# A change to a kernel

A Trainium2 kernel in raw Bass. Each change is traced through the code before it is run; then its result is given, and at the end why.

## The inputs

From the reference program:

~~~python
D_MODEL = 1024
BATCH = 1
SEQ = 256
DEPTH = 2
PLE_DIM = 256
D_FF = 2816
LN_EPS = 1e-5
DEEPNORM_ALPHA = (2 * DEPTH) ** 0.25
DEEPNORM_BETA = (8 * DEPTH) ** -0.25
MACARON_W = 0.5
RW_HEADS = 8
RW_HEAD = 64
RW_WIDTH = RW_HEADS * RW_HEAD
RW_DECAY_LORA = 64
RW_AAA_LORA = 64
RW_GATE_LORA = 160
RW_GN_EPS = 1e-5 * RW_HEAD
GLA_HEADS = 4
GLA_DK = 64
GLA_DV = 128
GLA_GATE_LORA = 16
GLA_GATE_NORM = 16.0
GLA_CHUNK = 64
GDN_HEADS = 4
GDN_DK = 128
GDN_DV = 128
GDN_CONV = 4
GDN_CHUNK = 64
HEAD_NORM_EPS = 1e-6
L2_EPS = 1e-6
N_BRANCH = 3
BRANCH_WIDTH = 512
RW_SPLITS = (RW_WIDTH, RW_WIDTH, RW_WIDTH, RW_DECAY_LORA, RW_AAA_LORA, RW_GATE_LORA)
GLA_SPLITS = (GLA_HEADS * GLA_DK, GLA_HEADS * GLA_DK, GLA_HEADS * GLA_DV, GLA_GATE_LORA, GLA_HEADS * GLA_DV)
GDN_QKV = GDN_HEADS * (2 * GDN_DK + GDN_DV)
GDN_SPLITS = (GDN_QKV, GDN_HEADS, GDN_HEADS, GDN_HEADS * GDN_DV)
RW_IN = sum(RW_SPLITS)
D_IN = sum(GROUP_SPLITS)
GRID_W = 64
CTX_LEN = 256
N_MIXERS = 2
def setup_inputs(seed=0):
    out = dict(first_inputs(seed))
    for name, value in second_inputs(seed + 1).items():
        if name != "x":
            out[name + "_2"] = value
    return out
def setup_inputs(seed=0):
    import zlib
    import numpy as np
    out = dict(_drawn_inputs(seed))
    spreads = {}
    factors = {'rw_w2': 8.0,
     'rw_a0': 8.0,
     'rw_a2': 3.638,
     'rw_k_k': 8.0,
     'rw_k_a': 8.0,
     'rw_r_k': 3.361,
     'rw_gn_g': 8.0,
     'rw_gn_b': 8.0,
     'gla_gk_w2': 8.0,
     'gla_norm_g': 8.0,
     'gdn_a_log': 3.57,
     'gdn_norm_g': 8.0,
     'ctx_2': 2.802,
     'norm_mix_w_2': 3.761,
     'attn_q_norm_2': 8.0,
     'attn_k_norm_2': 8.0,
     'hgrn_out_norm_2': 6.819,
     'norm_ffn_w_2': 3.311}
    for name, (base, spread) in spreads.items():
        noise = np.random.default_rng([zlib.crc32(name.encode()), seed]).standard_normal(out[name].shape)
        drawn = base * np.exp(spread * noise) if base else spread * noise
        out[name] = jnp.asarray(drawn.astype(out[name].dtype))
    for name, factor in factors.items():
        out[name] = (out[name] * factor).astype(out[name].dtype)
    return out
~~~

## The kernel

This version passes the check below. Parts that the changes do not touch are left out, as marked.

~~~python
from contextlib import ExitStack
import numpy as np
import concourse.bass as bass
from concourse import mybir
F32 = mybir.dt.float32
U32 = mybir.dt.uint32
ACT = mybir.ActivationFunctionType
ALU = mybir.AluOpType
AX = mybir.AxisListType
P = 128
D = 1024
KT = D // P
SEQ = 256
CTX = 256
DEPTH = 2
# ... lines 16 to 19 left out
C = 64
LEVELS = [1, 2, 4, 8, 16, 32]
RING = 3
# ... lines 23 to 31 left out
        self.wait_ge, self.sem_inc = eng.wait_ge, eng.sem_inc
    def up(self, sem, n=1):
        self.raised[sem.name] = self.raised.get(sem.name, 0) + n
        return n
    def sent(self, sem):
        return self.raised[sem.name]
    def due(self, sem, n=1):
        self.seen[sem.name] = self.seen.get(sem.name, 0) + n
        return self.seen[sem.name]
class Banks:
    def __init__(self, banks, filled, freed):
        self.banks, self.filled, self.freed = banks, filled, freed
        self.opened = self.taken = 0
    def next_free(self):
        return self.opened + 1
    def free_bank(self):
        self.opened += 1
        return self.banks[(self.opened - 1) % len(self.banks)]
    def next_filled(self):
        return self.taken + 1
    def filled_bank(self):
        self.taken += 1
        return self.banks[(self.taken - 1) % len(self.banks)]
def constants():
    p, f = np.arange(P)[:, None], np.arange(P)[None, :]
    same = p // C == f // C
    row, col = p % C, np.arange(C)[None, :]
# ... lines 59 to 62 left out
    def pair(h, right, left):
# ... lines 64 to 73 left out
    at, cols, n = {}, [], 0
    for name, m in parts.items():
        at[name] = (n, m.shape[1])
# ... lines 77 to 82 left out
def two_blocks(nc, a, out):
    ctx = ExitStack()
    with ctx:
# ... lines 86 to 100 left out
        bk_tok_ready = sem("bk_tok_ready")
# ... lines 102 to 130 left out
        dve_bank_filled = sem("dve_bank_filled")
        dve_bank_freed = sem("dve_bank_freed")
        dve_step = sem("dve_step")
# ... lines 134 to 157 left out
        level_masked = sem("level_masked")
        level_product_ready = sem("level_product_ready")
# ... lines 160 to 208 left out
        solve_started = sem("solve_started")
        solved = sem("solved")
# ... lines 211 to 241 left out
        bank_all = ctx.enter_context(nc.psum_tensor("bank", [P, 8, 512], F32))
        psum = [bank_all[:, i] for i in range(8)]
        to_dve = Banks(psum[:4], dve_bank_filled, dve_bank_freed)
        to_act = Banks(psum[4:], act_bank_filled, act_bank_freed)
        ring = sb("ring", [P, RING, 8, 512])
        xtok = sb("xtok", [P, 2, D])
        ctok = sb("ctok", [P, 2, D])
# ... lines 249 to 255 left out
        identc, pick = const("identc"), const("pick")
        inclU, strictU, causal2, resets = const("inclU"), const("strictU"), const("causal2"), const("resets")
        lvlT = const("lvlT").rearrange("p (l i) -> p l i", l=len(LEVELS))
# ... lines 259 to 274 left out
        def at(off, *shape):
            n = int(np.prod(shape))
            assert off + n <= arena_cols, (off, shape, arena_cols)
            v = arena[:, off:off + n]
            if len(shape) == 2:
                v = v.rearrange("p (a b) -> p a b", a=shape[0])
            if len(shape) == 3:
                v = v.rearrange("p (a b c) -> p a b c", a=shape[0], b=shape[1])
            if len(shape) == 4:
                v = v.rearrange("p (a b c d) -> p a b c d", a=shape[0], b=shape[1], c=shape[2])
            return v
        block = ctx.enter_context(nc.Block())
# ... lines 287 to 294 left out
        def sp_program(eng):
            sp = Side(eng)
            blocks = [0]
            def load(*parts):
                n = blocks[0]
                eng.wait_ge(block_used, sp.due(block_used))
                for k0, c0, src in parts:
                    kk, w = src.shape[1], src.shape[2]
                    if k0 is None:
                        dst = ring[:, n % RING].rearrange("p k n -> p (k n)")[:, 0:kk * w].rearrange(
                            "p (k n) -> p k n", n=w)
                    else:
                        dst = ring[:, n % RING, k0:k0 + kk, c0:c0 + w]
                    eng.dma_start(dst, src).then_inc(block_landed[n % RING], 16)
# ... lines 309 to 373 left out
            def mm(self, o, lhsT, rhs, start=True, stop=True):
                return self.e.matmul(o, lhsT, rhs, start=start, stop=stop, skip_group_check=True)
# ... lines 376 to 381 left out
            def block(self, parts=1):
                n = self.blocks % RING
                self.landed[n] = self.landed.get(n, 0) + 16 * parts
                self.wait_ge(block_landed[n], self.landed[n])
                self.blocks += 1
                return ring[:, n]
# ... lines 388 to 395 left out
        def pe_turn_x(pe, tts, banks):
            for tt, src in tts:
                pe.wait_ge(x_ready, pe.due(x_ready))
                for q in range(2):
                    pe.wait_ge(banks[q].freed, banks[q].next_free())
                    bank = banks[q].free_bank()
                    for k in range(4):
                        kt = 4 * q + k
                        mm = pe.turn(bank[:, k * P:(k + 1) * P], src[:, kt * P:(kt + 1) * P])
                        if k == 3:
                            mm.then_inc(banks[q].filled, 1)
        def pe_T(pe, blk, banks, c0, widths, T=SEQ, x=None):
            x = xT if x is None else x
            per = 512 // T
            for g in range(0, len(widths), per):
                pe.wait_ge(banks.freed, banks.next_free())
                bank = banks.free_bank()
                mine = widths[g:g + per]
                for j, w in enumerate(mine):
                    for k in range(KT):
# ... lines 416 to 419 left out
                        if j == len(mine) - 1 and k == KT - 1:
                            mm.then_inc(banks.filled, 1)
                    c0 += w
        def pe_tok(pe, blk, banks, c0, w, lhs, tts=(0, 1), K=KT, start=True, last=True, opened=None):
            if opened is None:
                opened = []
                for _ in tts:
                    pe.wait_ge(banks.freed, banks.next_free())
                    opened.append(banks.free_bank())
            for tt, bank in zip(tts, opened):
                for k in range(K):
# ... lines 431 to 433 left out
                    if last and k == K - 1:
                        mm.then_inc(banks.filled, 1)
# ... lines 436 to 492 left out
        def pe_ffn7(pe, between, in_down=None):
# ... lines 494 to 500 left out
            for b in range(11):
                between(b)
                n = 11 * f + b
                chain, single, pair = psum[b % 2], psum[2], psum[3]
# ... lines 505 to 536 left out
            for half in range(2 * w.streams):
                s, h = half // 2, 2 * passes_before(f) + half
                banks = psum[0:4] if half % 2 else psum[4:8]
                if half < 2:
                    ring_ = to_dve if half else to_act
                    pe.wait_ge(ring_.freed, ring_.next_free() + 3)
# ... lines 543 to 577 left out
        def act_ffn7(act, between, in_down=None, between_streams=None):
# ... lines 579 to 586 left out
            for b in range(11):
                between(b)
                n = 11 * f + b
                chain, pair = psum[b % 2], psum[3]
# ... lines 591 to 602 left out
            for half in range(2 * w.streams):
# ... lines 604 to 608 left out
                banks = psum[0:4] if half % 2 else psum[4:8]
                act.wait_ge(down_products, 7 * h + 1)
                act.wait_ge(down_read, h)
                e.copy(w.kept[:, 0], banks[0][:, 0:256]).then_inc(down_kept, act.up(down_kept))
                act.wait_ge(down_kept, act.sent(down_kept))
                act.wait_ge(down_products, 7 * h + 4)
                e.copy(w.kept[:, 1], banks[3][:, 0:256]).then_inc(down_kept, act.up(down_kept))
# ... lines 616 to 642 left out
        def dve_ffn7(dve, apply, early_rows=None, in_down=None):
# ... lines 644 to 661 left out
            for b in range(11):
                n = 11 * f + b
                single, pair = psum[2], psum[3]
# ... lines 665 to 691 left out
            last = 2 * w.streams - 1
            for half in range(2 * w.streams):
# ... lines 694 to 696 left out
                banks = psum[0:4] if half % 2 else psum[4:8]
# ... lines 698 to 712 left out
                def add(out_, a_, b_, done=dve_step):
                    v.tensor_tensor(out_, a_, b_, ALU.add).then_inc(done, dve.up(done))
                    dve.wait_ge(done, dve.sent(done))
# ... lines 716 to 835 left out
        def act_ln_turn(act, l, n, tt, qs, between=None):
            for q in qs:
                act.wait_ge(to_act.filled, to_act.next_filled())
                bank = to_act.filled_bank()
                for k in range(4):
# ... lines 841 to 843 left out
                    done = to_act.freed if k == 3 else act_step
                    ins.then_inc(done, act.up(done))
                    act.wait_ge(done, act.sent(done))
# ... lines 847 to 852 left out
        def dve_ln_turn(dve, l, n, tt, q):
            dve.wait_ge(to_dve.filled, to_dve.next_filled())
            bank = to_dve.filled_bank()
            for k in range(4):
# ... lines 857 to 859 left out
                done = to_dve.freed if k == 3 else dve_step
                ins.then_inc(done, dve.up(done))
                dve.wait_ge(done, dve.sent(done))
# ... lines 863 to 931 left out
        def pool_mix(pool, l):
# ... lines 933 to 951 left out
            for j, n in enumerate(("rw_gn_g", "rw_gn_b")):
                by_parity = a[n][l:l + 1, :].rearrange("a (h r n) -> a h r n", r=2, n=64)
                for par, r_ in enumerate(CHUNKS):
                    e.dma_start(gnp[r_, j, 0:256].rearrange("p (h n) -> p h n", n=64),
                                by_parity[:, :, par].broadcast_to([C, 4, 64])).then_inc(mix_rows_landed, 16)
            for j, n in enumerate(("gla_norm_g", "gdn_norm_g")):
                e.dma_start(normg[:, j], a[n][l:l + 1, :].broadcast_to([P, P])).then_inc(mix_rows_landed, 16)
            for j, n in enumerate(("gdn_a_log", "gdn_dt_bias")):
# ... lines 960 to 975 left out
        PREP_END = w.o
        k_T = w(4, SEQ)
        eL = w(4, SEQ)
        bT = w(4, SEQ)
# ... lines 980 to 985 stand in the diff
        bonus = small[:, 40:56]
        m = Bump(WORK)
        M4 = m(8, 4, C)
        Am = m(8, C)
        Pm = m(8, C)
# ... lines 991 to 999 stand in the diff
            pe.wait_ge(to_dve.freed, to_dve.next_free())
            bank = to_dve.free_bank()
            mm = pe.turn(bank[:, 0:P], rows[:])
            mm.then_inc(to_dve.filled, 1)
# ... lines 1004 to 1013 left out
            for rows_ in (slice(0, 64), slice(64, 128)):
                for pair in range(2):
                    pe.wait_ge(to_act.freed, to_act.next_free())
                    bank = to_act.free_bank()
                    for j in range(2):
                        hp = 2 * pair + j
# ... lines 1020 to 1022 left out
            for tt in range(2):
                pe.wait_ge(to_act.freed, to_act.next_free())
                bank = to_act.free_bank()
                for c in range(2):
                    ct = slice(tt * P + 64 * c, tt * P + 64 * c + 64)
                    for lo, g2 in ((loT[:, 1, ct], g2a), (loT[0:32, 2, ct], g2b)):
                        for par, r_ in enumerate(CHUNKS):
# ... lines 1030 to 1070 left out
        def pe_tok_steps(pe, blk, bank, tt, k0, k1):
            for k in range(k0, k1):
                mm = pe.mm(bank[:], x_lhs(k, tt), blk[:, k], k == 0, k == KT - 1)
                if k == 0:
                    pe.release(mm)
                if k == KT - 1:
                    mm.then_inc(to_act.filled, 1)
# ... lines 1078 to 1081 left out
        def act_gate(act, half, tt, first=None, last=None):
            if half == tt == 0 if first is None else first:
                if act.gates:
                    act.wait_ge(gates_used, act.due(gates_used))
                act.gates += 1
            act.wait_ge(to_act.filled, to_act.next_filled())
            bank = to_act.filled_bank()
            act.e.activation(gate_at(tt, half), bank[:].rearrange("p (a b) -> p a b", a=2),
                             ACT.Sigmoid).then_inc(to_act.freed, act.up(to_act.freed))
            act.wait_ge(to_act.freed, act.sent(to_act.freed))
            if half == tt == 1 if last is None else last:
                act.sem_inc(gates_ready, act.up(gates_ready))
# ... lines 1094 to 1207 left out
        def act_mix(act, l):
# ... lines 1209 to 1220 left out
            for tt in range(2):
                act.wait_ge(to_act.filled, to_act.next_filled())
                bank = to_act.filled_bank()
                act.e.copy(gla_v[:, tt], bank[:]).then_inc(to_act.freed, act.up(to_act.freed))
# ... lines 1225 to 1250 left out
        def act_rwkv_inputs(act):
# ... lines 1252 to 1259 left out
            for dst, col, ready in ((sw, W0, sw_ready), (bT, A0, a_ready)):
                for pair in range(2):
                    act.wait_ge(to_act.filled, to_act.next_filled())
                    bank = to_act.filled_bank()
                    for j in range(2):
                        hp = 2 * pair + j
                        ins = act.e.activation(dst[:, hp], bank[:, j * SEQ:(j + 1) * SEQ], ACT.Sigmoid,
# ... lines 1267 to 1274 left out
            for tt in range(2):
                act.wait_ge(to_act.filled, to_act.next_filled())
                bank = to_act.filled_bank()
                act.e.copy(g_tok[:, tt], bank[:]).then_inc(to_act.freed, act.up(to_act.freed))
                act.wait_ge(to_act.freed, act.sent(to_act.freed))
            act.sem_inc(g_ready, act.up(g_ready))
        def act_rwkv_exps(act):
            act.wait_ge(L_ready, act.due(L_ready))
            act.e.activation(eiL[:], eL[:], ACT.Exp, scale=RWK_C).then_inc(act_step, act.up(act_step))
            act.wait_ge(act_step, act.sent(act_step))
            act.e.activation(eL[:], eL[:], ACT.Exp, scale=-RWK_C).then_inc(act_step, act.up(act_step))
            act.wait_ge(act_step, act.sent(act_step))
            act.e.activation(eLx[:], eLx[:], ACT.Exp, scale=-RWK_C).then_inc(expL_ready, act.up(expL_ready))
# ... lines 1288 to 1299 stand in the diff
                                   ones[other].unsqueeze(1).broadcast_to([C, 4, P]), ACT.Copy, scale=0.0)
            ins.then_inc(act_step, act.up(act_step))
            act.wait_ge(act_step, act.sent(act_step))
        def act_head_std(act):
            act.wait_ge(head_var_ready, act.due(head_var_ready))
# ... lines 1305 to 1307 left out
        def dve_rwkv(dve):
            v = nc.vector
            tiles = [(loT, 0, 12, P), (loT, 1, 13, P), (loT, 2, 14, 32)]
            for dst, t0 in ((r_T, 0), (k_T, 4), (vT, 8)):
                tiles += [(dst, j, t0 + j, P) for j in range(4)]
            groups = [tiles[0:2], tiles[2:3]] + [tiles[i:i + 2] for i in range(3, 15, 2)]
            for gi, group in enumerate(groups):
# ... lines 1315 to 1372 left out
            v.tensor_tensor(k_T[:], k_T[:], sq[:], ALU.mult).then_inc(dve_step, dve.up(dve_step))
            dve.wait_ge(dve_step, dve.sent(dve_step))
            v.tensor_tensor(bT[:], bT[:], sw[:], ALU.mult).then_inc(dve_step, dve.up(dve_step))
# ... lines 1376 to 1388 left out
            v.tensor_tensor(k_T[:], k_T[:], eiL[:], ALU.mult).then_inc(dve_step, dve.up(dve_step))
            dve.wait_ge(dve_step, dve.sent(dve_step))
            v.tensor_tensor(bT[:], bT[:], eiL[:], ALU.mult).then_inc(rwkv_T_ready, dve.up(rwkv_T_ready))
# ... lines 1392 to 1407 left out
                dve.wait_ge(to_dve.freed, dve.sent(to_dve.freed))
            dve.sem_inc(v_tok_ready, dve.up(v_tok_ready))
            dve.wait_ge(g_ready, dve.due(g_ready))
            for tt in range(2):
# ... lines 1412 to 1432 stand in the diff
                        bank = to_dve.filled_bank()
                        v.tensor_copy(dst, bank[:, 0:256]).then_inc(to_dve.freed, dve.up(to_dve.freed))
                        dve.wait_ge(to_dve.freed, dve.sent(to_dve.freed))
                        dve.sem_inc(ready, dve.up(ready))
                    if (tt, c) != (1, 1):
# ... lines 1438 to 1441 left out
                        added = bank[:, 0:256].rearrange("p (a n) -> p a n", a=4)
                        if tt == c == 0:
                            v.tensor_tensor(Hst[:], added, decay, ALU.mult).then_inc(to_dve.freed, dve.up(to_dve.freed))
                            dve.wait_ge(to_dve.freed, dve.sent(to_dve.freed))
                            dve.sem_inc(state_ready, dve.up(state_ready))
                        else:
                            v.tensor_tensor(Hst[:], added, Hst[:], ALU.add).then_inc(to_dve.freed, dve.up(to_dve.freed))
# ... lines 1449 to 1462 left out
                v.tensor_reduce(small[:, 8:16], y3, AX.X, ALU.add).then_inc(dve_step, dve.up(dve_step))
# ... lines 1464 to 1476 left out
                ins = (v.tensor_tensor(t3, v_tok[:, tt].rearrange("p (h n) -> p h n", h=8),
                                             bonus[:, 8 * tt:8 * tt + 8].unsqueeze(2).broadcast_to([P, 8, 64]), ALU.mult))
# ... lines 1479 to 1487 left out
        def dve_head_var(dve, y3, t3, heads, n, eps):
# ... lines 1489 to 1491 left out
            v.tensor_reduce(small[:, 16:16 + heads], t3, AX.X, ALU.add).then_inc(dve_step, dve.up(dve_step))
# ... lines 1493 to 1499 left out
        def dve_head_scale(dve, y3, heads, n):
            v = nc.vector
            dve.wait_ge(head_std_ready, dve.due(head_std_ready))
            v.reciprocal(small[:, 24:32], small[:, 24:32]).then_inc(dve_step, dve.up(dve_step))
            dve.wait_ge(dve_step, dve.sent(dve_step))
# ... lines 1505 to 1510 stand in the diff
            ins.then_inc(dve_step, dve.up(dve_step))
            dve.wait_ge(dve_step, dve.sent(dve_step))
            ins = v.tensor_tensor(U, U, identc.unsqueeze(1).broadcast_to([P, 4, C]), ALU.add)
            ins.then_inc(solve_started, dve.up(solve_started))
            dve.wait_ge(solve_started, dve.sent(solve_started))
        def dve_solve(dve, AT, Tm, Um, Am):
            v = nc.vector
            for b in range(2):
                dve.wait_ge(to_dve.filled, to_dve.next_filled())
                bank = to_dve.filled_bank()
                ins = v.tensor_copy(Tm[:, 4 * b:4 * b + 4], bank[:, 0:4 * C].rearrange("p (h n) -> p h n", h=4))
                ins.then_inc(to_dve.freed, dve.up(to_dve.freed))
                dve.wait_ge(to_dve.freed, dve.sent(to_dve.freed))
            def mask(l, b):
                v.tensor_tensor(Am[:, 4 * b:4 * b + 4], AT(b), lvlT[:, l:l + 1].broadcast_to([P, 4, C]),
                                ALU.mult).then_inc(level_masked, dve.up(level_masked))
            for b in range(2):
                mask(1, b)
            for l in range(1, len(LEVELS)):
                for b in range(2):
                    dve.wait_ge(to_dve.filled, to_dve.next_filled())
                    bank = to_dve.filled_bank()
                    parts = bank[:].rearrange("p (x h n) -> p x h n", x=2, h=4)
                    X = Tm[:, 4 * b:4 * b + 4]
                    if l < len(LEVELS) - 1:
                        v.tensor_tensor(X, parts[:, 0], X, ALU.add).then_inc(dve_step, dve.up(dve_step))
                        mask(l + 1, b)
                    X = Um[:, 4 * b:4 * b + 4]
                    v.tensor_tensor(X, parts[:, 1], X, ALU.add).then_inc(to_dve.freed, dve.up(to_dve.freed))
                dve.wait_ge(to_dve.freed, dve.sent(to_dve.freed))
            dve.sem_inc(solved, dve.up(solved))
        def act_solve(act, Pm):
            for l in range(1, len(LEVELS)):
                for b in range(2):
                    act.wait_ge(to_act.filled, to_act.next_filled())
                    bank = to_act.filled_bank()
                    ins = act.e.copy(Pm[:, 4 * b:4 * b + 4], bank[:, 0:4 * C].rearrange("p (h n) -> p h n", h=4))
                    ins.then_inc(to_act.freed, act.up(to_act.freed))
                    act.wait_ge(to_act.freed, act.sent(to_act.freed))
                    act.sem_inc(level_product_ready, act.up(level_product_ready))
        CHUNKS = (slice(0, C), slice(C, 2 * C))
        def pe_solve(pe, Tm, Um, Am, Pm):
            for b in range(2):
                pe.wait_ge(solve_started, pe.due(solve_started))
                pe.wait_ge(to_dve.freed, to_dve.next_free())
                bank = to_dve.free_bank()
                for h in range(4):
                    for r_ in CHUNKS:
                        mm = pe.mm(bank[r_, h * C:(h + 1) * C], Um[r_, 4 * b + h], identc[r_])
                mm.then_inc(to_dve.filled, 1)
            added = {}
            for l in range(1, len(LEVELS)):
                for b in range(2):
                    pe.wait_ge(level_masked, pe.due(level_masked))
                    pe.wait_ge(to_act.freed, to_act.next_free())
                    bank = to_act.free_bank()
                    for h in range(4):
                        for r_ in CHUNKS:
                            mm = pe.mm(bank[r_, h * C:(h + 1) * C], Am[r_, 4 * b + h], Tm[r_, 4 * b + h])
                    mm.then_inc(to_act.filled, 1)
                for b in range(2):
                    pe.wait_ge(level_product_ready, pe.due(level_product_ready))
                    if b in added:
                        pe.wait_ge(to_dve.freed, added[b])
                    pe.wait_ge(to_dve.freed, to_dve.next_free())
                    bank = to_dve.free_bank()
                    added[b] = to_dve.opened + len(to_dve.banks)
                    if l < len(LEVELS) - 1:
                        for h in range(4):
                            for r_ in CHUNKS:
                                pe.mm(bank[r_, h * C:(h + 1) * C], Um[r_, 4 * b + h], Pm[r_, 4 * b + h])
                    for h in range(4, 8):
                        for r_ in CHUNKS:
                            mm = pe.mm(bank[r_, h * C:(h + 1) * C], Pm[r_, 4 * b + h - 4], Um[r_, 4 * b + h - 4])
                    mm.then_inc(to_dve.filled, 1)
            pe.wait_ge(solved, pe.due(solved))
        def pe_rwkv(pe):
            def turn_heads(bank, src, tt):
                for c in range(2):
                    for hp in range(4):
                        o = 64 * (4 * c + hp)
                        for r_ in CHUNKS:
# ... lines 1593 to 1598 left out
            for n in range(4):
                for hp in range(4):
                    o = 2 * (4 * n + hp)
                    for r_ in CHUNKS:
# ... lines 1603 to 1608 left out
            gate = {}
            def open_gate():
                pe.wait_ge(to_act.freed, to_act.next_free())
                gate["bank"] = to_act.free_bank()
            gate["block"] = pe.block()
            open_gate()
            pe_tok_steps(pe, gate["block"], gate["bank"], 1, 0, 5)
            pe.wait_ge(rwkv_T_ready, pe.due(rwkv_T_ready))
            pe.wait_ge(v_tok_ready, pe.due(v_tok_ready))
            for tt in range(2):
                for src in (bT, k_T):
                    pe.wait_ge(to_dve.freed, to_dve.next_free())
# ... lines 1621 to 1630 stand in the diff
                        ct = slice(tt * P + 64 * c, tt * P + 64 * c + 64)
                        for x, src in enumerate((k_T, bT)):
                            o = (2 * c + x) * 2 * C
                            for r_ in CHUNKS:
                                mm = pe.mm(bank[r_, o:o + 2 * C], src[r_, hp, ct], AR[r_, :, hp, ct])
# ... lines 1636 to 1643 stand in the diff
                    late = tt or c
                    def values(hp):
                        return v_tok[:, tt, 64 * (4 * c + hp):64 * (4 * c + hp) + 64]
                    def free_bank():
                        pe.wait_ge(to_dve.freed, to_dve.next_free())
                        return to_dve.free_bank()
                    def by_head(bank, terms, first, last):
                        for hp in range(4):
                            for i, (x, y) in enumerate(terms(hp)):
                                for r_ in CHUNKS:
                                    mm = pe.mm(bank[r_, hp * 64:(hp + 1) * 64], x[r_], y[r_],
                                               first and hp == i == 0, last)
# ... lines 1656 to 1661 left out
                    mm = by_head(x_bank, lambda hp: [(M4[:, 2 * hp + c, 0], values(hp))], True, not late)
# ... lines 1663 to 1666 left out
                    pe_tok_steps(pe, gate["block"], gate["bank"], 0, 4 * c, 4 * c + 1)
# ... lines 1668 to 1670 left out
                    if state_bank is not None:
                        by_head(state_bank, lambda hp: [(tok(BKtok[:, 1], hp), values(hp))], True, False)
                    by_head(o_bank, lambda hp: [(M4[:, 2 * hp + c, 1], values(hp))], True, False)
# ... lines 1674 to 1678 left out
                    pe_tok_steps(pe, gate["block"], gate["bank"], 0, 4 * c + 1, 4 * c + 2)
# ... lines 1680 to 1685 left out
                    pe_tok_steps(pe, gate["block"], gate["bank"], 0, 4 * c + 2, 4 * c + 4)
# ... lines 1687 to 1736 left out
        def dve_gla(dve):
# ... lines 1738 to 1790 left out
            for l, h in enumerate(LEVELS):
                dve.wait_ge(decay_ready, dve.due(decay_ready))
                for i, (dst, src) in enumerate(((gQ, q), (gkF, k))):
                    ins = v.tensor_tensor(halves(dst, h, True)[i], halves(src, h, True)[i], halves(gF, h, True)[i],
                                          ALU.mult)
                    done = level_ready if i else dve_step
                    ins.then_inc(done, dve.up(done))
                    dve.wait_ge(done, dve.sent(done))
# ... lines 1799 to 1840 left out
        def dve_branch_gate(dve, tt, which, gate):
# ... lines 1842 to 1846 left out
            v.tensor_tensor(y, y, gate, ALU.mult).then_inc(branch_ready, dve.up(branch_ready))
# ... lines 1848 to 1851 left out
        def pe_gla(pe):
# ... lines 1853 to 1872 left out
                    pe_tok_steps(pe, late["block"], late["bank"], n // KT, n % KT, n % KT + 1)
                if l == len(LEVELS):
                    pe.used()
            for l in range(1 + len(LEVELS)):
# ... lines 1877 to 1879 left out
                pair = []
# ... lines 1881 to 1945 left out
        def act_gdn(act):
            e = act.e
            act.wait_ge(softplus_in_ready, act.due(softplus_in_ready))
            e.copy(dspread[0:8], ident[0:8, 0:8].unsqueeze(2).broadcast_to([8, 8, P])).then_inc(act_step, act.up(act_step))
# ... lines 1950 to 1987 left out
        def dve_conv(dve):
            v = nc.vector
            for t in range(12):
# ... lines 1991 to 2001 left out
                for s in (1, 2, 3):
                    ins = v.scalar_tensor_tensor(out=y[:, s:], in0=x[:, 0:SEQ - s], scalar=tap(3 - s), in1=y[:, s:],
                                                 op0=ALU.mult, op1=ALU.add)
                    done = conv_ready if s == 3 else dve_step
                    ins.then_inc(done, dve.up(done))
                    dve.wait_ge(done, dve.sent(done))
# ... lines 2008 to 2319 left out
        def pe_ple_gate(pe, between_tiles=None):
            pe.wait_ge(xT_ready, pe.due(xT_ready))
            blocks = [pe.block(), pe.block()]
# ... lines 2323 to 2336 left out
        def act_ple_keep(act, dst, f, half, tt):
            act.wait_ge(to_act.filled, to_act.next_filled())
            bank = to_act.filled_bank()
            act.e.activation(dst[:, half, tt], bank[:], f).then_inc(to_act.freed, act.up(to_act.freed))
# ... lines 2341 to 2412 left out
        def act_ada_product(act, home=False):
            act.wait_ge(to_act.filled, to_act.next_filled())
            bank = to_act.filled_bank()
            act.e.copy(ada_rows[:, act.ada_rows % 2], bank[:, 0:P]).then_inc(to_act.freed, act.up(to_act.freed))
# ... lines 2417 to 2441 left out
        def act_turn_c(act):
# ... lines 2443 to 2453 left out
            act.e.copy(ln_cols, bank[:, 0:P]).then_inc(to_act.freed, act.up(to_act.freed))
# ... lines 2455 to 2462 left out
        def pe_norm_mod(pe, streams, homes=None, shared=False):
            for s in streams:
                pe.wait_ge(xn_ready, pe.due(xn_ready, 2))
                for q in range(4):
                    ring_ = to_dve if shared and q % 2 else to_act
                    pe.wait_ge(ring_.freed, ring_.next_free())
                    bank = ring_.free_bank()
                    for j in range(2):
                        for tt in range(2):
# ... lines 2472 to 2474 left out
                            if j and tt:
                                mm.then_inc(ring_.filled, 1)
            if shared:
                pe.wait_ge(xT_dve_ready, pe.due(xT_dve_ready))
        def pe_norm_tile(pe, s, tt, last=False):
            pe.wait_ge(xn_ready, pe.due(xn_ready))
            for q in range(2):
                ring_ = to_dve if last and q else to_act
                pe.wait_ge(ring_.freed, ring_.next_free())
# ... lines 2484 to 2487 left out
                mm.then_inc(ring_.filled, 1)
# ... lines 2489 to 2493 left out
        def act_norm_tiles(act, l, which, streams):
            act_prepare_sqrt(act)
            for s in streams:
                for tt in range(2):
                    act_std(act, 1)
                    t0 = s * SEQ + tt * P
                    for q in range(1 if (s, tt) == (streams[-1], 1) else 2):
                        act.wait_ge(to_act.filled, to_act.next_filled())
                        bank = to_act.filled_bank()
                        for j in range(4):
# ... lines 2504 to 2506 left out
                            done = to_act.freed if j == 3 else act_step
                            ins.then_inc(done, act.up(done))
                            act.wait_ge(done, act.sent(done))
            act.sem_inc(xT_ready, act.up(xT_ready))
        def dve_norm_last(dve, l, which, s):
# ... lines 2512 to 2514 left out
            for j in range(4):
# ... lines 2516 to 2518 left out
                done = to_dve.freed if j == 3 else dve_step
                ins.then_inc(done, dve.up(done))
                dve.wait_ge(done, dve.sent(done))
            dve.sem_inc(xT_dve_ready, dve.up(xT_dve_ready))
        def dve_norm_half(dve, l, which, s):
            for q in (1, 3):
                dve.wait_ge(to_dve.filled, to_dve.next_filled())
                bank = to_dve.filled_bank()
                for j in range(2):
# ... lines 2528 to 2531 left out
                    done = to_dve.freed if j else dve_step
                    ins.then_inc(done, dve.up(done))
                    dve.wait_ge(done, dve.sent(done))
# ... lines 2535 to 2573 left out
        def dve_norm_tile(dve, s, tt, homes=None):
# ... lines 2575 to 2634 left out
        def pe_gate_rows(pe, streams, diag, banks=to_dve):
            for i in range(2 * len(streams)):
                pe.wait_ge(diag_ready, pe.due(diag_ready))
                pe.wait_ge(banks.freed, banks.next_free())
                bank = banks.free_bank()
                mm = pe.mm(bank[:], ones, diag[:, i])
                mm.then_inc(banks.filled, 1)
# ... lines 2642 to 2783 left out
        def act_attention(act):
            e = act.e
            for n in range(5):
                if n < 4:
# ... lines 2788 to 2796 left out
                    e.copy(qk_tok[:, tt, 1024:1280], bank[:, 0:256]).then_inc(to_act.freed, act.up(to_act.freed))
# ... lines 2798 to 2816 left out
                if n == 3:
                    for tt in range(4):
                        act.wait_ge(to_act.filled, to_act.next_filled())
                        bank = to_act.filled_bank()
                        e.copy(av_tok[:, tt], bank[:, 0:256]).then_inc(to_act.freed, act.up(to_act.freed))
# ... lines 2822 to 2853 left out
        def dve_attention(dve):
# ... lines 2855 to 2857 left out
            for tt in QKV_ORDER:
# ... lines 2859 to 2863 left out
                v.tensor_reduce(am[:, 0:20], sq3, AX.X, ALU.add).then_inc(dve_step, dve.up(dve_step))
# ... lines 2865 to 2924 left out
            def scale(u):
# ... lines 2926 to 2930 left out
                for j in range(n):
                    ins = v.tensor_scalar(probs(u, j), probs(u, j), r[:, j:j + 1], None, ALU.mult)
                    done = probs_scaled if j == n - 1 else dve_step
                    ins.then_inc(done, dve.up(done))
# ... lines 2935 to 3252 left out
        def dve_hgrn(dve):
# ... lines 3254 to 3258 left out
            v.tensor_tensor(lvl, lvl, lvlT, ALU.add).then_inc(dve_step, dve.up(dve_step))
            dve.wait_ge(dve_step, dve.sent(dve_step))
            one_row = ones[:, 0:1].broadcast_to([P, SEQ])
            def step(ins, done=dve_step):
                ins.then_inc(done, dve.up(done))
                dve.wait_ge(done, dve.sent(done))
# ... lines 3265 to 3271 left out
            for back in range(2):
# ... lines 3273 to 3293 left out
                to = F3 if back else z[:, 0]
# ... lines 3295 to 3407 left out
        def act_parameters(act):
# ... lines 3409 to 3411 left out
            act.e.copy(cols[:], bank[:, 0:P]).then_inc(act_step, act.up(act_step))
# ... lines 3413 to 3520 left out
        def first_pe(pe):
# ... lines 3522 to 3524 left out
            for l in range(DEPTH):
                last = l == DEPTH - 1
# ... lines 3527 to 3541 left out
        def first_act(act):
# ... lines 3543 to 3545 left out
            for l in range(DEPTH):
                last = l == DEPTH - 1
# ... lines 3548 to 3566 left out
        def first_dve(dve):
# ... lines 3568 to 3571 left out
            for l in range(DEPTH):
                last = l == DEPTH - 1
# ... lines 3574 to 3653 left out
~~~

## The check

Each version is built for the chip and then run in the instruction-level simulator with its race detector on. The run must end, and the outputs must be finite and agree with the reference within bounds. A version can fail by a data race, a semaphore race, a deadlock, NaN or inf, wrong values, a read of memory that it has not written, or a refusal by the build. The simulator fills memory that was never written with NaN and refuses most reads of bytes that still belong to an earlier tile.

## Change 1, to the kernel above

~~~diff
--- before.py
+++ after.py
@@ -980,6 +980,8 @@
         AR = at(w.o, 2, 4, SEQ)
         Xr = at(w.o + 8 * SEQ, 256)
         SAr = at(w.o + 8 * SEQ + 256, 256)
+        BKtok_late = at(w.o + 8 * SEQ + 512, 2, 512)
+        Am_odd = at(w.o + 12 * SEQ + 512, 8, C)
         w.o += 16 * SEQ
         v_tok = w(2, 512)
         g_tok = w(2, 512)
@@ -991,9 +993,14 @@
         BKtok = m(2, 512)
         gn_tmp = m(512)
         Hst = m(4, 64)
+        M4_late = m(8, 4, C)
         assert m.o <= PREP_END
-        Tm = ctok[:, 0, 0:8 * C].rearrange("p (h n) -> p h n", h=8)
-        Um = ctok[:, 1, 0:8 * C].rearrange("p (h n) -> p h n", h=8)
+        Tm, Tm_late = (ctok[:, 0, o:o + 8 * C].rearrange("p (h n) -> p h n", h=8) for o in (0, 512))
+        Um, Um_late = (ctok[:, 1, o:o + 8 * C].rearrange("p (h n) -> p h n", h=8) for o in (0, 512))
+        kb = k_T[:].rearrange("p k t -> p (k t)"), bT[:].rearrange("p k t -> p (k t)")
+        late8 = [x[:, o:o + 8 * C].rearrange("p (h n) -> p h n", h=8) for x in kb for o in (0, 512)]
+        M4s, BKs, Ts, Us = (M4, M4_late), (BKtok, BKtok_late), (Tm, Tm_late), (Um, Um_late)
+        As, Ps = ((Am, Am_odd), (late8[0], late8[1])), (Pm, late8[2])
         dif = eiL[:, 0:2]
         def pe_mix(pe, l):
             pe.wait_ge(rows_landed, pe.due(rows_landed, 16 * 9))
@@ -1288,12 +1295,11 @@
             act.wait_ge(expL_ready, act.sent(expL_ready))
         def act_rwkv(act):
             act_gate(act, 0, 1, True, False)
+            act_gate(act, 1, 1, False, False)
+            act_solve_pair(act)
             for tt in range(2):
-                act_solve(act, Pm)
                 act_gate(act, tt, 0, False, tt == 1)
                 act_head_std(act)
-                if tt == 0:
-                    act_gate(act, 1, 1, False, False)
         def act_clear(act, x, c):
             other = CHUNKS[1 - c]
             ins = act.e.activation(x[other].rearrange("p (a n) -> p a n", n=P),
@@ -1412,21 +1418,21 @@
                 for j in range(2):
                     dve.wait_ge(to_dve.filled, to_dve.next_filled())
                     bank = to_dve.filled_bank()
-                    v.tensor_copy(BKtok[:, j], bank[:]).then_inc(to_dve.freed, dve.up(to_dve.freed))
+                    v.tensor_copy(BKs[tt][:, j], bank[:]).then_inc(to_dve.freed, dve.up(to_dve.freed))
                     dve.wait_ge(to_dve.freed, dve.sent(to_dve.freed))
                 dve.sem_inc(bk_tok_ready, dve.up(bk_tok_ready))
                 for hp in range(4):
                     dve.wait_ge(to_dve.filled, to_dve.next_filled())
                     bank = to_dve.filled_bank()
                     ins = v.tensor_tensor(
-                        M4[:, 2 * hp:2 * hp + 2].rearrange("p c (x a) n -> p c x (a n)", x=2),
+                        M4s[tt][:, 2 * hp:2 * hp + 2].rearrange("p c (x a) n -> p c x (a n)", x=2),
                         bank[:].rearrange("p (c x n) -> p c x n", c=2, x=2),
                         causal2.unsqueeze(1).unsqueeze(1).broadcast_to([P, 2, 2, 2 * C]), ALU.mult)
                     ins.then_inc(to_dve.freed, dve.up(to_dve.freed))
                     dve.wait_ge(to_dve.freed, dve.sent(to_dve.freed))
-                for b in range(2):
-                    dve_solve_start(dve, Um[:, 4 * b:4 * b + 4], M4[:, 4 * b:4 * b + 4, 2])
-                dve_solve(dve, lambda b: M4[:, 4 * b:4 * b + 4, 2], Tm, Um, Am)
+                dve_pair_start(dve, tt)
+            dve_solve_pair(dve)
+            for tt in range(2):
                 for c in range(2):
                     for dst, ready in ((Xr, x_rows_ready), (SAr, sa_ready)):
                         dve.wait_ge(to_dve.filled, to_dve.next_filled())
@@ -1505,6 +1511,130 @@
             ins = v.tensor_tensor(y3, y3, small[:, 24:24 + heads].unsqueeze(2).broadcast_to([P, heads, n]), ALU.mult)
             ins.then_inc(dve_step, dve.up(dve_step))
             dve.wait_ge(dve_step, dve.sent(dve_step))
+        def dve_pair_start(dve, tt):
+            v = nc.vector
+            U, AT = Us[tt], M4s[tt][:, :, 2]
+            v.tensor_tensor(U, AT, lvlT[:, 0:1].broadcast_to([P, 8, C]), ALU.mult).then_inc(dve_step, dve.up(dve_step))
+            dve.wait_ge(dve_step, dve.sent(dve_step))
+            ins = v.tensor_tensor(U, U, identc.unsqueeze(1).broadcast_to([P, 8, C]), ALU.add)
+            ins.then_inc(solve_started, dve.up(solve_started))
+            dve.wait_ge(solve_started, dve.sent(solve_started))
+        def dve_solve_pair(dve):
+            v = nc.vector
+            last = len(LEVELS) - 1
+            def mask(tt, l):
+                ins = v.tensor_tensor(As[tt][l % 2], M4s[tt][:, :, 2], lvlT[:, l:l + 1].broadcast_to([P, 8, C]), ALU.mult)
+                ins.then_inc(dve_step, dve.up(dve_step))
+                dve.wait_ge(dve_step, dve.sent(dve_step))
+            def eight(bank, o=0, n=4):
+                return bank[:, o:o + n * C].rearrange("p (h n) -> p h n", h=n)
+            for tt in range(2):
+                mask(tt, 1)
+                for dst, n in ((Ts[tt], 8), (Us[tt][:, 4:8], 4)):
+                    dve.wait_ge(to_dve.filled, to_dve.next_filled())
+                    bank = to_dve.filled_bank()
+                    v.tensor_copy(dst, eight(bank, 0, n)).then_inc(to_dve.freed, dve.up(to_dve.freed))
+                    dve.wait_ge(to_dve.freed, dve.sent(to_dve.freed))
+                dve.sem_inc(level_masked, dve.up(level_masked))
+                mask(tt, 2)
+            for l in range(1, last + 1):
+                for tt in range(2):
+                    T_filled = to_dve.next_filled()
+                    pair = [to_dve.filled_bank()]
+                    U_filled = to_dve.next_filled()
+                    pair.append(to_dve.filled_bank())
+                    if l < last:
+                        dve.wait_ge(to_dve.filled, T_filled)
+                        for b, bank in enumerate(pair):
+                            X = Ts[tt][:, 4 * b:4 * b + 4]
+                            done = level_masked if b else dve_step
+                            v.tensor_tensor(X, eight(bank), X, ALU.add).then_inc(done, dve.up(done))
+                    dve.wait_ge(to_dve.filled, U_filled)
+                    for b, bank in enumerate(pair):
+                        X = Us[tt][:, 4 * b:4 * b + 4]
+                        if b and l == last:
+                            ins = v.tensor_copy(X, eight(bank, 4 * C))
+                        else:
+                            ins = v.tensor_tensor(X, eight(bank, 4 * C), X, ALU.add)
+                        ins.then_inc(to_dve.freed, dve.up(to_dve.freed))
+                    dve.wait_ge(to_dve.freed, dve.sent(to_dve.freed))
+                    if l + 2 <= last:
+                        mask(tt, l + 2)
+            dve.sem_inc(solved, dve.up(solved))
+        def act_solve_pair(act):
+            for l in range(1, len(LEVELS)):
+                for tt in range(2):
+                    for b in range(2):
+                        act.wait_ge(to_act.filled, to_act.next_filled())
+                        bank = to_act.filled_bank()
+                        ins = act.e.copy(Ps[tt][:, 4 * b:4 * b + 4], bank[:, 0:4 * C].rearrange("p (h n) -> p h n", h=4))
+                        ins.then_inc(to_act.freed, act.up(to_act.freed))
+                        act.wait_ge(to_act.freed, act.sent(to_act.freed))
+                        act.sem_inc(level_product_ready, act.up(level_product_ready))
+        def pe_solve_pair(pe):
+            last = len(LEVELS) - 1
+            def free_bank(ring_):
+                pe.wait_ge(ring_.freed, ring_.next_free())
+                return ring_.free_bank()
+            def at_head(bank, r_, h, o=0):
+                return bank[r_, o + h * C:o + (h + 1) * C]
+            for tt in range(2):
+                pe.wait_ge(solve_started, pe.due(solve_started))
+                bank = free_bank(to_dve)
+                for h in range(8):
+                    for r_ in CHUNKS:
+                        mm = pe.mm(at_head(bank, r_, h), Us[tt][r_, h], identc[r_])
+                mm.then_inc(to_dve.filled, 1)
+                bank = free_bank(to_dve)
+                for h in range(4):
+                    for s, r_ in enumerate(CHUNKS):
+                        mm = pe.mm(at_head(bank, CHUNKS[1 - s], h), identc[r_], Us[tt][r_, 4 + h])
+                mm.then_inc(to_dve.filled, 1)
+            added, pairs = {}, {}
+            def masked_product(tt, l):
+                pe.wait_ge(level_masked, pe.due(level_masked))
+                pair = [free_bank(to_act), free_bank(to_act)]
+                for h in range(4):
+                    for b, bank in enumerate(pair):
+                        for s, r_ in enumerate(CHUNKS):
+                            mm = pe.mm(at_head(bank, CHUNKS[s ^ b], h), As[tt][l % 2][r_, 4 * b + h], Ts[tt][r_, 4 * b + h])
+                        if h == 3:
+                            mm.then_inc(to_act.filled, 1)
+            def T_product(tt, l):
+                pe.wait_ge(level_product_ready, pe.due(level_product_ready, 2))
+                if tt in added:
+                    pe.wait_ge(to_dve.freed, added[tt])
+                pairs[tt] = [free_bank(to_dve), free_bank(to_dve)]
+                added[tt] = to_dve.opened + len(to_dve.banks)
+                if l == last:
+                    return
+                for h in range(4):
+                    for b, bank in enumerate(pairs[tt]):
+                        for s, r_ in enumerate(CHUNKS):
+                            mm = pe.mm(at_head(bank, CHUNKS[s ^ b], h), Us[tt][r_, 4 * b + h], Ps[tt][r_, 4 * b + h])
+                mm.then_inc(to_dve.filled, 1)
+            def U_product(tt, l):
+                straight, crossed = pairs[tt]
+                for h in range(4):
+                    for r_ in CHUNKS:
+                        mm = pe.mm(at_head(straight, r_, h, 4 * C), Ps[tt][r_, h], Us[tt][r_, h])
+                    for s, r_ in enumerate(CHUNKS):
+                        to = CHUNKS[1 - s if l == last else s]
+                        mm = pe.mm(at_head(crossed, to, h, 4 * C), Ps[tt][r_, 4 + h], Us[tt][r_, 4 + h], True, l < last)
+                    if l == last:
+                        for s, r_ in enumerate(CHUNKS):
+                            mm = pe.mm(at_head(crossed, CHUNKS[1 - s], h, 4 * C), identc[r_], Us[tt][r_, 4 + h], False, True)
+                mm.then_inc(to_dve.filled, 2 if l == last else 1)
+            for l in range(1, last + 1):
+                masked_product(0, l)
+                if l > 1:
+                    U_product(1, l - 1)
+                masked_product(1, l)
+                T_product(0, l)
+                U_product(0, l)
+                T_product(1, l)
+            U_product(1, last)
+            pe.wait_ge(solved, pe.due(solved))
         def dve_solve_start(dve, U, AT):
             v = nc.vector
             ins = v.tensor_tensor(U, AT, lvlT[:, 0:1].broadcast_to([P, 4, C]), ALU.mult)
@@ -1621,10 +1751,6 @@
                     bank = to_dve.free_bank()
                     turn_heads(bank, src, tt)
                 for hp in range(4):
-                    if hp == 2 and tt:
-                        gate["block"] = pe.block()
-                        open_gate()
-                        pe_tok_steps(pe, gate["block"], gate["bank"], 1, 0, KT)
                     pe.wait_ge(to_dve.freed, to_dve.next_free())
                     bank = to_dve.free_bank()
                     for c in range(2):
@@ -1636,8 +1762,14 @@
                     mm.then_inc(to_dve.filled, 1)
                 if tt == 0:
                     pe_tok_steps(pe, gate["block"], gate["bank"], 1, 5, KT)
-                pe.wait_ge(bk_tok_ready, pe.due(bk_tok_ready))
-                pe_solve(pe, Tm, Um, Am, Pm)
+            blocks = [gate["block"], pe.block()]
+            open_gate()
+            pe_tok_steps(pe, blocks[1], gate["bank"], 1, 0, KT)
+            pe.wait_ge(bk_tok_ready, pe.due(bk_tok_ready, 2))
+            pe_solve_pair(pe)
+            for tt in range(2):
+                gate["block"] = blocks[tt]
+                M4, BKtok, Um = M4s[tt], BKs[tt], Us[tt]
                 open_gate()
                 for c in range(2):
                     ct = slice(tt * P + 64 * c, tt * P + 64 * c + 64)
~~~

### Trace

1. The hunks, in order.
 - Buffers: `BKtok_late` and `Am_odd` go into the tail of the `AR` reservation, and `M4_late` goes at the end of Bump `m`. `Tm_late` and `Um_late` take `ctok[:, 0/1, 512:1024]`. `late8` aliases `k_T` and `bT`. `M4s`, `BKs`, `Ts`, `Us`, `As` and `Ps` are indexed by `tt`.
 - `act_rwkv`: gate (1,1) moves ahead of one `act_solve_pair`.
 - `dve_rwkv`: both tiles are prepared first, then `dve_solve_pair` runs, then the output loop.
 - New solve functions for DVE, ACT and PE, touching the `to_dve` and `to_act` banks, `solve_started`, `level_masked`, `level_product_ready` and `solved`.
 - `pe_rwkv`: the `hp == 2 and tt` gate is removed, two gate blocks are held, `bk_tok_ready` is waited for by 2, and names are rebound per `tt`.

2. Space. `AR` is 2·4·256 = 2048 columns, `Xr` ends at 2304 and `SAr` at 2560. `BKtok_late` takes 2560 to 3584 and `Am_odd` 3584 to 4096. The reservation `w.o += 16 * SEQ` is 4096, an exact fit. `ctok` rows have D = 1024 columns, so 512+512 fits. `M4_late` adds 8·4·64 = 2048 columns before `assert m.o <= PREP_END`; the lines fixing WORK and PREP_END are left out, so this total cannot be formed.

3. Does `late8` overwrite `k_T` or `bT` while they are still wanted? As[1] lies in `k_T` and Ps[1] in `bT`. Their printed readers on PE are `turn_heads(bank, src, tt)` and `pe.mm(..., src[r_, hp, ct], AR[...])`. DVE reaches `mask(1, 1)` only after taking all four M4 banks of tt=1, whose `filled` follows those matmuls. ACT writes `late8[2]` only after `masked_product(1, 1)` fills. The printed readers are finished by then. Which earlier preparation tensors use `M4_late`'s bytes is in left-out lines.

4. Rebinding `M4, BKtok, Um = M4s[tt], BKs[tt], Us[tt]` makes these names local to `pe_rwkv`. The printed uses come after the assignment, inside lambdas that `by_head` calls at once. No earlier printed use remains.

5. Gate ring order. PE opens `to_act` for gate (0,1), then for (1,1) from `blocks[1]`, then the solve pairs, then gate (tt,0). ACT takes (0,1), (1,1), `act_solve_pair`, (tt,0): the same order. Two weight blocks held in RING = 3 leave a slot, so removing the old take at hp == 2 starves nothing visible.

6. Counts. `solve_started`: DVE raises 1 per tt and PE takes 1 per tt. `level_masked`: 1 initial plus 4 T updates (l = 1..4) makes 5 per tt, against five calls of `masked_product`. `level_product_ready`: 2 per (tt, l), taken by `due(..., 2)`. `filled`: T gives 1 and U gives 1 for two banks; at l = 5 T returns early and U gives 2. DVE's T_filled and U_filled are taken+1 and taken+2, and PE's fill order T0, U0, T1, U1 matches DVE's order. An increment of 2 on a matmul is unusual: the Trainium skill says compute semaphores increment by 1, without saying that the builder refuses 2.

7. Can the rings deadlock? Each tt opens two of four `to_dve` banks. `T_product(0, 2)` waits for `added[0]`, which DVE supplies after U0 of l = 1, already issued. `U_product(1, 1)` is issued before `masked_product(1, 2)`, which needs tt=1's T update of l = 1, already fillable from T1. The middle trip l = 3 has the same shape. At the last, `U_product(1, 5)` is issued before `solved` is awaited. No cycle.

8. Values of the crossed half. The second starting bank stores chunk s of heads 4..7 at rows 1-s, so Us[:, 4:8] is swapped. P for b = 1 goes to `CHUNKS[s ^ b]`, also swapped; T comes back straight; U for l < 5 stays at s. At l = 5 the product crosses to 1-s and the identity matmul adds U with start False onto bits that the immediately preceding start set, per head. DVE then copies. The algebra holds. WAR on As: `mask(tt, l + 2)` rewrites As[l % 2] after U_filled of l, later than `masked_product(tt, l)`. WAR on Ps: ACT writes after `masked_product(tt, l+1)` fills, which follows `U_product(tt, l)` in PE order, and matmuls complete in program order.

9. What orders the two halves of one bank? `T_product(0, 1)` writes columns 0..255 of both banks in `pairs[0]`, and its last matmul does `mm.then_inc(to_dve.filled, 1)`. PE's next call is `U_product(0, 1)`, which writes `at_head(straight, r_, h, 4 * C)` and the same for `crossed`: columns 256..511 of the same two banks. It contains no wait. DVE passes `dve.wait_ge(to_dve.filled, T_filled)` on T's increment alone and issues `v.tensor_tensor(X, eight(bank), X, ALU.add)`, reading columns 0..255 of those banks over all 128 partitions. U's 16 matmuls write both halves of the partitions.

10. Does some other semaphore separate them? PE's preceding waits are `level_product_ready`, `added` and `freed`, all met before T. DVE's U_filled wait comes after the T reads are issued. So the DVE read and the PE writes share a bank and quadrants with no order between them. The old `pe_solve` raised `filled` once, after both halves, so its reader always followed the last write.

11. Do disjoint columns excuse it? The Trainium skill's PSUM page says a TensorE write with a VectorE read in one 2 KiB bank and quadrant collides even at disjoint columns, is not arbitrated, and gives wrong data; guarding must be by bank and quadrant, not by address. A bank here is 512 fp32, so both halves are one bank.

12. Is it only tt = 0? For tt = 1, `masked_product(0, l+1)` stands between T and `U_product(1, l)`, but its `level_masked` wait is met by tt=0's T update, earlier than tt=1's T read. The same gap exists for l = 1..4. At l = 5 there is no T read, so that level is free of it. ACT's copy of `pair[0]` while PE ends `pair[1]` uses different banks.

13. Weighing. Counts, slots and algebra close; the left-out overlap under `M4_late` and the increment of 2 stay minor. The unordered T read against U writes in one PSUM bank arises at the first level on both tiles, with PE issuing U immediately after releasing T. The forecast is a PSUM bank conflict reported as a data race, first at l = 1, tt = 0. The remaining doubt is whether the detector judges by bank or by bytes.

Verdict before the run: it fails with a data race (chance of passing: 35 in 100).

### Result

The version failed with a data race.

~~~text
PsumBankConflict: PSUM bank conflict (core 0): PE WRITE(bank) and the earlier PE WRITE(bank) both use PSUM bank 1, partitions 0-31, and nothing orders them: the earlier instruction is PE instruction #1650 and engine PE is only synchronized with PE instructions through #1618. PSUM collision: two Tensor Engine matmuls from different row tiles (stationary operands at SBUF partitions 64 and 0, tiling mode 64x64) write the same PSUM bank quadrant (partitions 0-63 and 0-63) without ordering. The PE array runs different row tiles of one tiling mode concurrently; on trn2 this is NRT error 1004 (PSUM_COLLISION) at 4 or more fp32 columns per matmul and silently wrong sums at 1-2 columns.
Prior Instruction I-2458 :  PE Matmult out=[dt.float32@bank_set+704:[[4096, 64], [1, 64]]] in=[dt.float32@arena_set+1737424:[[26944, 64], [1, 64]], dt.float32@ctok_set+132544:[[2048, 64], [1, 64]]] start_tensor_calc=True stop_tensor_calc=True tile_size=(64, 64) tile_position=(64, 0)  update:S[dve_bank_filled]++1
Current Instruction I-2461 :  PE Matmult out=[dt.float32@bank_set+768:[[4096, 64], [1, 64]]] in=[dt.float32@ctok_set+1280:[[2048, 64], [1, 64]], dt.float32@arena_set+12816:[[26944, 64], [1, 64]]] start_tensor_calc=True stop_tensor_calc=True tile_size=(64, 64) tile_position=(0, 0) 
~~~

## Trying a fix

PE #1650 (I-2458) is the last matmul of `T_product(0, 1)`: offset 704 is bank 1, column 192, partitions 0-63, from `Us` head 7 at SBUF partition 64. I-2461 is the first crossed matmul of `U_product(0, 1)`: column 256, the same partitions, from `Ps` head 4 at partition 0. T writes to `CHUNKS[s ^ b]`, U to `CHUNKS[s]`, and no wait orders these row tiles; PE is synchronized only through #1618. The early T release and swapped U half set this off. Steps 9-12 found the same gap only against DVE's read. A repair can end T's matmuls and DVE's reads before U writes. DVE's T update raises `level_masked` after both, so `U_product` should take that count; `masked_product` then needs its own only at l = 1.

~~~diff
--- before.py
+++ after.py
@@ -1593,5 +1593,6 @@
             added, pairs = {}, {}
             def masked_product(tt, l):
-                pe.wait_ge(level_masked, pe.due(level_masked))
+                if l == 1:
+                    pe.wait_ge(level_masked, pe.due(level_masked))
                 pair = [free_bank(to_act), free_bank(to_act)]
                 for h in range(4):
@@ -1615,4 +1616,6 @@
                 mm.then_inc(to_dve.filled, 1)
             def U_product(tt, l):
+                if l < last:
+                    pe.wait_ge(level_masked, pe.due(level_masked))
                 straight, crossed = pairs[tt]
                 for h in range(4):
~~~

The wait orders T's writes and DVE's reads before U on both tiles. Two takes at l = 1 and eight in `U_product` keep ten, in DVE's order 1 to 10. Each later `masked_product` follows its tile's counted `U_product`. DVE's T update needs only T's `filled`, so no cycle forms. At l = 5 the crossed bank keeps one row tile per quadrant. The overlap under `M4_late` could still hide a second fault, but passing is likelier. Chance of passing: 77 in 100.

The patched version passed the check.

The run confirms that the new wait in `U_product` closes the reported conflict and that the counts and rings end, with values in bounds; the patched version was not run on a chip. It did not test the PE pair and the DVE pair apart. The patch cures the fault and leaves the change's paired solve whole. It gives up the overlap of U's matmuls with DVE's T update, for l = 1 to 4.

Two sentences of the try need correction. The early T release did not set off the reported conflict: an increment holds nothing back on PE, so the two row tiles would be unordered with `filled` raised only after U as well. It opened the DVE pair. And DVE's T update does not need only T's `filled`: in program order it also follows DVE's wait for the preceding U product of the other tile. PE issues that product earlier, so there is still no cycle.

## Why change 1 failed

The deciding rule is in the message and on the Trainium skill's PSUM page: two row tiles of one tiling mode may not write one bank × quadrant unordered. The page reports error 1004 at 4 or more columns; here there are 64, so a chip is at risk too. Program order of matmuls does not satisfy it.

The old `pe_solve` also put both products in one bank, but wrote `bank[r_, ...]` from `r_` throughout, so each quadrant had one row tile.

The trace in hindsight. The outcome came by another pair. Steps 9 to 11 picked the right bank and the right two products, but paired DVE's T read with PE's U writes; the message names two PE writes. Step 13 forecast the right kind of fault, on the right tile, but its pair, "unordered T read against U writes", is false as the conflict met first. Its "on both tiles, with PE issuing U immediately after releasing T" is false for tt = 1, where, as step 12 says, `masked_product(0, l+1)` stands between. Step 8 recorded where the values land (T "comes back straight", U "stays at s"), but not that T's matmuls for b = 1 cross the halves to get there, and did not test row tiles.

The DVE pair is also unordered in the failing version, though no run reported it. In the patched version `U_product` waits for `level_masked`, raised after DVE's T reads, so that pair is ordered too.

The program was built, so `M4_late` met the assert and the builder accepted the increment of 2. Steps 2 and 3 left overlap with preparation tensors to left-out lines; the patched version passed with those slots unchanged.

To carry over. When a change lets matmuls from one partition half write the other half's PSUM partitions, check for every bank that holds several products that each quadrant is written from one row tile per tiling mode, or that a wait or an explicit drain separates the two.
